# Transformer layer: two self-attention kinds, cross-attention and top-k mixture of experts

A Trainium2 kernel in raw Bass, and a series of changes to it. Each change is traced through the code, then its result is given.

The kernel runs one transformer layer as a sequence of stages, each but the last closed by `barrier`, with separate instruction streams for the sync, gpsimd, scalar, tensor and vector engines. Within a stage the engines are ordered by counting semaphores; a `Handoff` pairs a `full` and a `free` counter for a buffer, and `base` carries the counts on from earlier stages. The expert stage loops over work items: gpsimd gathers token rows into `xg`, the tensor engine transposes them and forms gate, up and down products from weights in `slots`, the vector and scalar engines build `act_t`, and gpsimd scatters `y_sb` to `d_y`. The vector engine computes the indices of item i + 1 during item i, and the PSUM banks `pt` alternate between the transposes going in and those coming out.

## The inputs

The reference program's inputs, by name, type and shape:

~~~text
x: float32 [1, 1024, 1024]
mem: float32 [1, 256, 1024]
ln_mix: float32 [1, 1024]
w_in: float32 [1, 1024, 1960]
q_norm: float32 [1, 256]
w_q_up: float32 [1, 256, 768]
kv_norm: float32 [1, 128]
w_kv_up: float32 [1, 128, 1024]
b_forget: float32 [1, 8]
g_out_mla: float32 [1, 512]
g_out_fox: float32 [1, 512]
w_o: float32 [1, 1024, 1024]
ln_cross: float32 [1, 1024]
mem_norm: float32 [1, 1024]
w_xq: float32 [1, 1024, 1024]
w_mem_kv: float32 [1, 1024, 2048]
w_xo: float32 [1, 1024, 1024]
ln_ffn: float32 [1, 1024]
w_router: float32 [1, 1024, 32]
b_router: float32 [1, 32]
w_gate_up: float32 [1, 32, 1024, 2048]
b_gate_up: float32 [1, 32, 2048]
w_down: float32 [1, 32, 1024, 1024]
b_down: float32 [1, 32, 1024]
ln_final: float32 [1024]
~~~

## The kernel

This version passes the check below. Parts that the changes do not touch are left out, as marked.

~~~python
from contextlib import ExitStack
import concourse.bass as bass
import numpy as np
from concourse import mybir
F32 = mybir.dt.float32
BF16 = mybir.dt.bfloat16
I32 = mybir.dt.int32
U32 = mybir.dt.uint32
ALU = mybir.AluOpType
ACT = mybir.ActivationFunctionType
AX = mybir.AxisListType.X
P = 128
EPS = 1e-6
MASKED = -1e30
class Handoff:
    def __init__(self, sem, name):
        self.full = sem(name + "_full")
        self.free = sem(name + "_free")
        self.base = 0
    def after(self, fills):
        later = object.__new__(Handoff)
        later.full, later.free, later.base = self.full, self.free, self.base + fills
        return later
# ... lines 24 to 43 left out
def build(nc, S, a, out):
    T, D, NT, KD, H, FW, E, CAP = S.T, S.D, S.NT, S.KD, S.H, S.FW, S.E, S.CAP
    ctx = ExitStack()
    with ctx:
        def sem(name):
            return ctx.enter_context(nc.semaphore(name))
        base = (nc.sbuf_base + 63) // 64 * 64
        class Region:
            def __init__(self, start, end):
                self.at, self.end = base + int(start * 1024), base + int(end * 1024)
            def __call__(self, name, shape, dt=F32):
                t = nc.alloc_sbuf_tensor_at(name, shape, dt, offset=self.at)
                size = int(np.prod(shape[1:])) * (2 if dt == BF16 else 4)
                self.at += (size + 63) // 64 * 64
                assert self.at <= self.end, (name, (self.at - base) / 1024)
                return t
# ... lines 60 to 173 left out
        SLOTS = 6
# ... lines 175 to 202 left out
        def scratch(name, shape, dt=F32):
            return nc.dram_tensor(name, shape, dt, kind="Internal").ap()
# ... lines 205 to 211 left out
        bank = [ctx.enter_context(nc.psum_tensor(f"bank{b}", [P, 512], F32)) for b in range(4)]
        wide = [ctx.enter_context(nc.psum_tensor(f"wide{b}", [P, 1024], F32)) for b in range(2)]
        pt = bank[0:2]
        pp = bank[2:4]
        def bank_u(g):
            return wide[0][:, g * 512:(g + 1) * 512]
        bank_c = wide[1]
        pp2 = [wide[0][:, 0:512], wide[0][:, 512:1024]]
        SCALE = [float(S.DQ) ** -0.5, float(S.DN) ** -0.5]
        A_ST = [(1, 2, S.DQ), (0, 3, S.DQ), (1, 3, S.DQ), (0, 4, S.DQ), (1, 4, P), (0, 5, P)]
        A_PT = [5, 4]
        def b_groups():
            used, plan = [0, 0], []
            for n in range(2 * NT):
                mine = []
                for g in range((n % NT) // 4 + 1):
                    b = (n + g) % 2
                    used[b] += 1
                    mine.append((g, b, used[b]))
                plan.append(mine)
            return plan, used
        B_PLAN, B_PT = b_groups()
        B_GRP1 = sum(len(g) > 1 for g in B_PLAN)
        ld = {n: sem("ld_" + n) for n in (
            "small", "mem", "w_mem_k", "w_mem_v", "w_in", "rope", "w_o", "w_xq", "w_xo",
            "w_r", "bias", "g_fin")}
        stage_end, passed = sem("stage_end"), sem("passed")
        init = sem("init")
        ENGINES = 5
        def barrier(eng, n):
            eng.drain().then_inc(stage_end, 1)
            eng.wait_ge(stage_end, ENGINES * n)
        m_ss, m_rs, m_n = sem("m_ss"), sem("m_rs"), sem("m_n")
        m_pt = [Handoff(sem, f"pt{b}") for b in range(2)]
        m_pp = [Handoff(sem, f"pp{b}") for b in range(2)]
        a_pt = [m_pt[b].after(S.MT * KD // 8) for b in range(2)]
        a_pp = [m_pp[b].after((KD // 2 + S.MT * D // 512) // 2) for b in range(2)]
# ... lines 249 to 256 left out
        def turn_in_use(b, i, k):
            return e_pt[b].base + k if isinstance(i, int) and i == 0 else e_pt[b].base + 4 * i - 2 + k
        def turn_out_use(b, i, k):
            return e_pt[b].base + 4 * i + 4 + k
        e_gu = [x_pp[b].after(2 * NT) for b in range(2)]
        a_x = Handoff(sem, "a_x")
        a_ss, a_rstd, a_lss, a_lrstd = sem("a_ss"), sem("a_rstd"), sem("a_lss"), sem("a_lrstd")
        a_xn = Handoff(sem, "a_xn")
        a_xt, a_latn, a_latt = sem("a_xt"), sem("a_latn"), sem("a_latt")
        a_pu = [Handoff(sem, f"a_pu{b}") for b in range(2)]
        a_pc = Handoff(sem, "a_pc")
        a_fz, a_fl, a_logf = sem("a_fz"), sem("a_fl"), sem("a_logf")
        a_up, a_qk = sem("a_up"), sem("a_qk")
        a_st = [Handoff(sem, f"a_st{g}") for g in range(7)]
        b_in = [Handoff(sem, f"b_in{y}") for y in range(2)]
        b_cneg = Handoff(sem, "b_cneg")
        b_s = [Handoff(sem, f"b_s{b}") for b in range(2)]
        b_nm = sem("b_nm")
        b_p = [Handoff(sem, f"b_p{b}") for b in range(2)]
        b_ptd, b_pta = sem("b_ptd"), sem("b_pta")
        c_ss, c_rstd = sem("c_ss"), sem("c_rstd")
        c_on = Handoff(sem, "c_on")
        c_x = Handoff(sem, "c_x")
        c_ot = sem("c_ot")
        x_ss, x_rstd, x_hn, x_hnt, x_qx = sem("x_ss"), sem("x_rstd"), sem("x_hn"), sem("x_hnt"), sem("x_qx")
        x_s = Handoff(sem, "x_s")
        x_nm, x_p, x_pn, x_pxt, x_ox = sem("x_nm"), sem("x_p"), sem("x_pn"), sem("x_pxt"), sem("x_ox")
        x_w = [Handoff(sem, f"x_w{b}") for b in range(2)]
        r_ss, r_rstd, r_rnt, r_idx, r_ex, r_sel = (
            sem("r_ss"), sem("r_rstd"), sem("r_rnt"), sem("r_idx"), sem("r_ex"), sem("r_sel"))
        r_rn = Handoff(sem, "r_rn")
        r_st = sem("r_st")
        r_pl = Handoff(sem, "r_pl")
        r_rank = sem("r_rank")
        r_cnt = sem("r_cnt")
        e_w = [Handoff(sem, f"e_w{c}") for c in range(SLOTS)]
        e_hot, e_ix = sem("e_hot"), sem("e_ix")
        e_idx = sem("e_idx")
        e_xg = sem("e_xg")
        e_y = Handoff(sem, "e_y")
        e_left = sem("e_left")
        e_dn = [Handoff(sem, f"e_dn{b}") for b in range(2)]
        e_xt, e_glu, e_sig, e_act, e_yt = sem("e_xt"), sem("e_glu"), sem("e_sig"), sem("e_act"), sem("e_yt")
        f_y = [Handoff(sem, f"f_y{b}") for b in range(2)]
        f_acc, f_ss, f_rstd, f_o = sem("f_acc"), sem("f_ss"), sem("f_rstd"), sem("f_o")
        f_out = [sem(f"f_out{b}") for b in range(2)]
        def apart(eng):
            eng.sem_inc(passed, 1)
        block = ctx.enter_context(nc.Block())
        def rows(w):
            return w.rearrange("(k p) n -> p k n", p=P)
        @block.sync
        def _(sp):
            def load(dst, src, s):
                sp.dma_start(dst, src).then_inc(s, 16)
            load(const[:, :], a["const"], ld["small"])
            load(mem_sb[:, :, :], a["mem"][0].rearrange("(t p) d -> p t d", p=P), ld["mem"])
# ... lines 314 to 328 left out
            def load_x(i):
                sp.wait_ge(a_x.free, i + 1)
                load(x_sb[:, :], a["x"][0, bass.ds(i * P, P), :], a_x.full)
# ... lines 332 to 371 left out
            def expert_part(c, e):
                if c < 4:
                    return a["w_gu"][bass.ds(e * 4 + c, 1), :, :, :].rearrange("a p k n -> (a p) k n")
                return a["w_dn"][bass.ds(e * 2 + c - 4, 1), :, :, :].rearrange("a p k n -> (a p) k n")
# ... lines 376 to 388 left out
            def refill(i, e):
                for c in range(SLOTS):
                    sp.wait_ge(e_w[c].free, i)
                    load(slots[c][:, :, :], expert_part(c, e), e_w[c].full)
# ... lines 393 to 409 left out
        def _(po):
            po.memset(half[:, :], -0.5).then_inc(init, 1)
            po.memset(ones[:, :], 1.0).then_inc(init, 1)
            po.memset(ones_b[:, :], 1.0).then_inc(init, 1)
            po.memset(mv[:, :], 1.0)
            po.drain()
# ... lines 416 to 418 left out
            po.tensor_copy(mv[:, :].rearrange("p (n c) -> p n c", c=4)[:, :, 0], pcol.to_broadcast([P, NT * E]))
            po.tensor_copy(ident_b[:, :], ident).then_inc(init, 1)
            po.tensor_copy(mask_b[:, :], mask).then_inc(init, 1)
            po.tensor_tensor(before_b[:, :], tri, ident, ALU.subtract).then_inc(init, 1)
            def power(dst, src, n, k):
                po.tensor_scalar(dst, src, 1.0 / n, EPS, ALU.mult, ALU.add)
                po.drain()
                return po.tensor_tensor(dst, dst, half[:, 0:k], ALU.pow)
            po.wait_ge(m_ss, S.MT)
            power(mem_ss[:, 2:2 + S.MT], mem_ss[:, 0:S.MT], D, S.MT).then_inc(m_rs, 1)
            barrier(po, 1)
            def a_latent(i):
                po.wait_ge(a_lss, i + 1)
                apart(po)
                power(st_a[:, 6:7], st_a[:, 2:3], S.QR, 1)
                power(st_a[:, 7:8], st_a[:, 3:4], S.KR, 1).then_inc(a_lrstd, 1)
            def a_pre(i):
                po.wait_ge(a_ss, i + 1)
                apart(po)
                power(st_a[:, 4:5], st_a[:, 0:1], D, 1).then_inc(a_rstd, 1)
            a_pre(0)
            with po.Fori(0, NT - 1) as i:
                a_latent(i)
                a_pre(i + 1)
            a_latent(NT - 1)
            barrier(po, 2)
            barrier(po, 3)
            with po.Fori(0, NT) as i:
                po.wait_ge(c_ss, i + 1)
                apart(po)
                power(st_c[:, 2:4], st_c[:, 0:2], FW, 2).then_inc(c_rstd, 1)
            barrier(po, 4)
            with po.Fori(0, NT) as i:
                po.wait_ge(x_ss, i + 1)
                apart(po)
                power(st_x[:, 1:2], st_x[:, 0:1], D, 1).then_inc(x_rstd, 1)
            barrier(po, 5)
            with po.Fori(0, NT) as i:
                po.wait_ge(r_ss, i + 1)
                apart(po)
                power(st_r[:, 1:2], st_r[:, 0:1], D, 1).then_inc(r_rstd, 1)
            barrier(po, 6)
            po.memset(xg[:, :, :], 0.0)
            po.drain()
            def gather(i):
                po.wait_ge(e_idx, i + 1)
                apart(po)
                for hb in range(2):
                    po.indirect_dma_start(
                        out=xg[:, hb, :], out_offset=None, in_=d_xn,
                        in_offset=bass.IndirectOffsetOnAxis(ap=gidx[:, hb:hb + 1], axis=0),
                        bounds_check=T - 1, oob_is_err=False).then_inc(e_xg, 16)
            def scatter(i):
                po.wait_ge(e_y.full, i + 1)
                apart(po)
                for hb in range(2):
                    po.indirect_dma_start(
                        out=d_y, out_offset=bass.IndirectOffsetOnAxis(ap=sidx[:, hb:hb + 1], axis=0),
                        in_=y_sb[:, hb, :], in_offset=None,
                        bounds_check=T * S.TOP - 1, oob_is_err=False).then_inc(e_y.free, 16)
            po.sem_inc(e_left, 1)
            gather(0)
            def step(i):
                gather(i + 1)
                scatter(i)
                po.wait_ge(e_y.free, 32 * (i + 1))
                po.sem_inc(e_left, 1)
            with po.Fori(0, E) as i:
                step(i)
            with po.Fori(E, S.ITEMS) as i:
                active = po.value_load(items[0:1, 2, bass.ds(i, 1)], min_val=0, max_val=1)
                with po.If(active > 0):
                    step(i)
            po.sem_inc(f_out[0], 16)
            po.sem_inc(f_out[1], 16)
            barrier(po, 7)
            with po.Fori(0, NT) as i:
                po.wait_ge(f_ss, i + 1)
                apart(po)
                power(st_fin[:, 1:2], st_fin[:, 0:1], D, 1).then_inc(f_rstd, 1)
        @block.scalar
        def _(ac):
# ... lines 501 to 505 left out
            for t in range(S.MT):
                ac.activation(mem_n[:, t, :], mem_sb[:, t, :], ACT.Copy, scale=mem_ss[:, 2 + t:3 + t]).then_inc(m_n, 1)
            barrier(ac, 1)
            for g in range(7):
# ... lines 510 to 513 left out
            def a_pre(i):
                ac.wait_ge(a_x.full, 16 * (i + 1))
                ac.activation(sq_a[:, :], x_sb[:, :], ACT.Square, accum_out=st_a[:, 0:1])
                ac.drain().then_inc(a_ss, 1)
                ac.wait_ge(a_rstd, i + 1)
                ac.wait_ge(a_xn.free, i + 1)
                ac.activation(xn[:, :], x_sb[:, :], ACT.Copy, scale=st_a[:, 4:5]).then_inc(a_xn.full, 1)
                ac.drain().then_inc(a_x.free, 1)
            def a_main(i, pre):
# ... lines 523 to 530 left out
                ac.wait_ge(a_pp[1].full, a_pp[1].base + 2 * i + 1)
                ac.activation(fq_sb[:, :], pp[1][:, :], ACT.Copy).then_inc(a_pp[1].free, 1)
                if pre:
                    a_pre(i + 1)
                ac.wait_ge(a_pp[0].full, a_pp[0].base + 2 * i + 2)
                ac.activation(fk_sb[:, :], pp[0][:, :], ACT.Copy).then_inc(a_pp[0].free, 1)
                hq = H // 2
                for g in range(2):
                    ac.wait_ge(a_pu[g].full, 2 * i + 1)
                    ac.activation(q_sb[:, hq * g:hq * (g + 1), :],
                                  bank_u(g)[:, 0:hq * S.DQ].rearrange("p (h c) -> p h c", h=hq),
                                  ACT.Copy).then_inc(a_pu[g].free, 1)
                for g in range(2):
                    ac.wait_ge(a_pu[g].full, 2 * i + 2)
                    kv = bank_u(g).rearrange("p (h c) -> p h c", h=hq)
                    ac.activation(k_sb[:, hq * g:hq * (g + 1), 0:S.DN], kv[:, :, 0:S.DN], ACT.Copy)
                    ac.activation(
                        v_mla[:, bass.ds(i, 1), hq * g * S.DV:hq * (g + 1) * S.DV].rearrange(
                            "p o (h c) -> p (o h) c", h=hq),
                        kv[:, :, S.DN:], ACT.Copy).then_inc(a_pu[g].free, 1)
                ac.drain().then_inc(a_up, 1)
                ac.wait_ge(a_pp[1].full, a_pp[1].base + 2 * i + 2)
                ac.activation(v_fox[:, bass.ds(i, 1), :].rearrange("p o c -> p (o c)"), pp[1][:, :],
                              ACT.Copy).then_inc(a_pp[1].free, 1)
                for g, (b, k, top) in enumerate(A_ST):
                    ac.wait_ge(a_st[g].free, 16 * (i + 1))
                    ac.wait_ge(a_pt[b].full, a_pt[b].base + A_PT[b] * i + k)
                    dst = (*st_q, *st_f)[g]
                    ac.activation(dst[:, :, :], pt[b][0:top, :].rearrange("p (h t) -> p h t", h=4),
                                  ACT.Copy).then_inc(a_pt[b].free, 1)
                    ac.drain().then_inc(a_st[g].full, 1)
            a_pre(0)
# ... lines 563 to 568 left out
            def b_exp(h, n):
                y, i, b = n // NT, n % NT, n % 2
                L = P * (i + 1)
                ac.wait_ge(b_nm, 2 * NT * h + n + 1)
                ac.wait_ge(b_p[b].free, NT * h + n // 2 + 1)
                src = wide[b] if y == 0 else biased[b]
                e = ac.activation(prob[b][:, 0:L], src[:, 0:L], ACT.Exp, bias=nm[:, n:n + 1], scale=SCALE[y],
                                  accum_out=rs[:, n:n + 1])
                if y == 0:
                    e.then_inc(b_s[b].free, 1)
                ac.drain().then_inc(b_p[b].full, 1)
            def b_second(h, n):
                if len(B_PLAN[n]) > 1:
                    g, b, k = B_PLAN[n][1]
                    ac.wait_ge(b_pt[b].full, b_pt[b].base + B_PT[b] * h + k)
                    m = (n % NT) - 3
                    ac.activation(prob_t[n % 2][:, 4:4 + m, :].rearrange("p k t -> p (k t)"), pt[b][:, 0:m * P],
                                  ACT.Copy).then_inc(b_pt[b].free, 1)
                    ac.drain().then_inc(b_pta, 1)
            with ac.Fori(0, H) as h:
# ... lines 589 to 614 left out
            def x_pre(i):
                ht = h_res[:, bass.ds(i, 1), :].rearrange("p o c -> p (o c)")
                ac.activation(sq_c[:, :], ht, ACT.Square, accum_out=st_x[:, 0:1])
                ac.drain().then_inc(x_ss, 1)
                ac.wait_ge(x_rstd, i + 1)
                apart(ac)
                ac.activation(hn[:, :], ht, ACT.Copy, scale=st_x[:, 1:2]).then_inc(x_hn, 1)
            def x_main(i, pre):
                for g in range(2):
                    ac.wait_ge(x_pp[g].full, x_pp[g].base + 2 * i + 1)
                    ac.activation(qx_t[:, 4 * g:4 * g + 4, :].rearrange("p k t -> p (k t)"), pp[g][:, :],
                                  ACT.Copy).then_inc(x_pp[g].free, 1)
                ac.drain().then_inc(x_qx, 1)
                ac.wait_ge(x_nm, i + 1)
# ... lines 629 to 636 left out
                for g in range(2):
                    ac.wait_ge(x_pp[g].full, x_pp[g].base + 2 * i + 2)
                    ac.activation(ox_t[:, 4 * g:4 * g + 4, :].rearrange("p k t -> p (k t)"), pp[g][:, :],
                                  ACT.Copy).then_inc(x_pp[g].free, 1)
                ac.drain().then_inc(x_ox, 1)
            x_pre(0)
# ... lines 643 to 649 left out
            def r_pre(i):
                ht = h_res[:, bass.ds(i, 1), :].rearrange("p o c -> p (o c)")
                ac.activation(sq_r[:, :], ht, ACT.Square, accum_out=st_r[:, 0:1])
                ac.drain().then_inc(r_ss, 1)
                ac.wait_ge(r_rstd, i + 1)
                ac.wait_ge(r_rn.free, i + 1)
                ac.wait_ge(r_st, 16 * (i + 1))
                apart(ac)
                ac.activation(rn[:, :], ht, ACT.Copy, scale=st_r[:, 1:2])
                ac.drain().then_inc(r_rn.full, 1)
            def r_gate(i):
                ac.wait_ge(r_idx, i + 1)
                gt = gates[:, bass.ds(i, 1), :].rearrange("p o c -> p (o c)")
                ac.activation(gt, val8[:, 0:S.TOP], ACT.Exp, bias=st_r[:, 4:5], accum_out=st_r[:, 5:6])
                ac.drain().then_inc(r_ex, 1)
# ... lines 665 to 667 left out
                r_gate(i)
            r_gate(NT - 1)
            barrier(ac, 6)
            for hd in e_dn:
                ac.sem_inc(hd.free, 1)
            ac.wait_ge(ld["bias"], 32)
            def step(i, e):
                for m in range(KD):
                    ac.wait_ge(e_glu, KD * i + m + 1)
                    ac.activation(sig[m % 2][:, :], glu[m % 2][:, :], ACT.Sigmoid, scale=1.702).then_inc(e_sig, 1)
                for m in range(KD):
                    b, k = (m // 2) % 2, m // 4 + 1
                    if m % 2 == 0:
                        ac.wait_ge(e_dn[b].full, 2 * i + k)
                    x = ac.activation(y_t[:, m, :], pp2[b][:, (m % 2) * CAP:(m % 2 + 1) * CAP], ACT.Identity,
                                      bias=b_dn[:, bass.ds(e * KD + m, 1)])
                    if m % 2 == 1:
                        x.then_inc(e_dn[b].free, 1)
                ac.drain().then_inc(e_yt, 1)
                ac.wait_ge(e_left, i + 1)
                for g in range(4):
                    b, k = g % 2, g // 2 + 1
                    ac.wait_ge(e_pt[b].full, turn_out_use(b, i, k))
                    hb, half_d = g // 2, g % 2
                    ac.activation(y_sb[:, hb, half_d * 512:(half_d + 1) * 512], pt[b][:, :],
                                  ACT.Copy).then_inc(e_pt[b].free, 1)
                ac.drain().then_inc(e_y.full, 1)
            with ac.Fori(0, E) as i:
                step(i, i)
            with ac.Fori(E, S.ITEMS) as i:
                active = ac.value_load(items[0:1, 2, bass.ds(i, 1)], min_val=0, max_val=1)
                with ac.If(active > 0):
                    e = ac.value_load(items[0:1, 0, bass.ds(i, 1)], min_val=0, max_val=E - 1)
                    step(i, e)
            barrier(ac, 7)
            with ac.Fori(0, NT // 2) as u:
                i = 2 * u
                for b in range(2):
                    ac.wait_ge(f_acc, i + b + 1)
                    ac.activation(sq_f[:, :], acc[b][:, :], ACT.Square, accum_out=st_fin[:, 0:1])
# ... lines 708 to 712 left out
        @block.tensor
        def _(pe):
            def transposes(dst, srcs, idn):
                for j, s in enumerate(srcs):
                    m = pe.transpose(dst[0:s.shape[-1], j * P:j * P + s.shape[0]], s, idn)
                return m
            def product(dst, parts):
                for k, (l, r_) in enumerate(parts):
                    m = pe.matmul(dst, l, r_, start=(k == 0), stop=(k == len(parts) - 1))
                return m
            pe.wait_ge(init, 6)
            pe.wait_ge(ld["small"], 64)
            pe.wait_ge(m_n, S.MT)
            n = 0
            for t in range(S.MT):
                for g in range(KD // 4):
                    b = n % 2
                    pe.wait_ge(m_pt[b].free, n // 2 + 1)
                    transposes(pt[b], [mem_n[:, t, (4 * g + j) * P:(4 * g + j + 1) * P] for j in range(4)],
                               ident).then_inc(m_pt[b].full, 1)
                    n += 1
# ... lines 734 to 755 left out
            def turn(i, b, k, srcs, idn):
                pe.wait_ge(a_pt[b].free, a_pt[b].base + A_PT[b] * i + k)
                return transposes(pt[b], srcs, idn).then_inc(a_pt[b].full, 1)
            def project(i, b, k, c0, c1):
                pe.wait_ge(a_pp[b].free, a_pp[b].base + 2 * i + k)
                product(pp[b][:, 0:c1 - c0], [(xt[:, kk, :], w_in[:, kk, c0:c1]) for kk in range(KD)])\
                    .then_inc(a_pp[b].full, 1)
            with pe.Fori(0, NT) as i:
# ... lines 764 to 779 left out
                for g in range(2):
                    pe.wait_ge(a_pu[g].free, 2 * i + 2)
                    product(bank_u(g), [(lat_t[:, 2, :], w_ku[:, g * 512:(g + 1) * 512])]).then_inc(a_pu[g].full, 1)
                project(i, 1, 2, S.LAT + 2 * FW, S.IN)
                pe.wait_ge(a_logf, i + 1)
                pe.wait_ge(a_pc.free, i + 1)
                product(bank_c[0:H, 0:P], [(fz[:, 5, :], tri), (rsum[:, :], ones[:, :])]).then_inc(a_pc.full, 1)
                pe.wait_ge(a_qk, i + 1)
                for g, (b, k, _) in enumerate(A_ST[0:4]):
                    src = (q_sb, k_sb)[g // 2]
# ... lines 790 to 794 left out
            def scores(h, n):
                y, i, b = n // NT, n % NT, n % 2
                L = P * (i + 1)
# ... lines 798 to 849 left out
            def x_out(i):
                pe.wait_ge(x_ox, i + 1)
                for g in range(2):
                    pe.wait_ge(x_w[g].free, i + 1)
                    product(wide[1][:, g * 512:(g + 1) * 512],
                            [(ox_t[:, k, :], w_xo[:, k, g * 512:(g + 1) * 512]) for k in range(KD)])\
                        .then_inc(x_w[g].full, 1)
            def x_body(i, before):
                pe.wait_ge(x_hn, i + 1)
                for g in range(2):
# ... lines 860 to 899 left out
            with pe.Fori(0, NT) as i:
                pe.wait_ge(r_rn.full, i + 1)
                for g in range(2):
                    pe.wait_ge(r_pt[g].free, r_pt[g].base + i + 1)
                    transposes(pt[g], [rn[:, j * P:(j + 1) * P] for j in range(4 * g, 4 * g + 4)], ident)\
                        .then_inc(r_pt[g].full, 1)
                pe.drain().then_inc(r_rn.free, 1)
                pe.wait_ge(r_rnt, i + 1)
                pe.wait_ge(r_pl.free, i + 1)
                product(pp[0][:, 0:E], [(rn_t[:, k, :], w_r[:, k, :]) for k in range(KD)]).then_inc(r_pl.full, 1)
            pe.wait_ge(r_sel, NT)
            for t in range(NT):
                m = product(pp[1][:, t * E:(t + 1) * E],
                            [(before_b[:, :], sel_b[:, t, :]), (ones_b[:, :], run_b[:, t, :])])
            m.then_inc(r_rank, 1)
            product(wide[0][:, 0:E], [(ones_b[:, :], run_b[:, NT, :])]).then_inc(r_cnt, 1)
            barrier(pe, 6)
            def e_index(i, e):
                pe.wait_ge(e_hot, i + 1)
                for hb in range(2):
                    m = product(wide[1][:, hb * 4:hb * 4 + 4],
                                [(hot[:, t, hb * P:(hb + 1) * P],
                                  mv4[:, t, bass.ds(e, 1), :].rearrange("p o c -> p (o c)")) for t in range(NT)])
                m.then_inc(e_ix, 1)
            def e_turn_in(i):
                pe.wait_ge(e_xg, 32 * (i + 1))
                for g in range(4):
                    b, k = g % 2, g // 2 + 1
                    pe.wait_ge(e_pt[b].free, turn_in_use(b, i, k))
                    transposes(pt[b], [xg[:, j % 2, (2 * g + j // 2) * P:(2 * g + j // 2 + 1) * P] for j in range(4)],
                               ident).then_inc(e_pt[b].full, 1)
            def e_turn_out(i):
                pe.wait_ge(e_yt, i + 1)
                for g in range(4):
                    b, k = g % 2, g // 2 + 1
                    pe.wait_ge(e_pt[b].free, turn_out_use(b, i, k))
                    hb, hd = g // 2, g % 2
                    transposes(pt[b], [y_t[:, 4 * hd + j, hb * P:(hb + 1) * P] for j in range(4)],
                               ident).then_inc(e_pt[b].full, 1)
            SIZES = [128, 160, 192, 224, 256]
            def by_size(rows_, body):
                def pick(sizes):
                    if len(sizes) == 1:
                        body(sizes[0])
                    else:
                        with pe.If(rows_ <= sizes[0]):
                            body(sizes[0])
                        with pe.Else():
                            pick(sizes[1:])
                pick(SIZES)
            def e_gate_up(i, m0, m1, w):
                for m in range(m0, m1):
                    c, b = m // 2, m % 2
                    if m % 2 == 0:
                        pe.wait_ge(e_w[c].full, 16 * (i + 1))
                    pe.wait_ge(e_gu[b].free, e_gu[b].base + 4 * i + m // 2 + 1)
                    for u in range(2):
                        x = product(pp[b][:, u * CAP:u * CAP + w],
                                    [(slots[c][:, k, u * CAP + (m % 2) * P:u * CAP + (m % 2 + 1) * P], xe_t[:, k, 0:w])
                                     for k in range(KD)])
                    x.then_inc(e_gu[b].full, 1)
                    if m % 2 == 1:
                        pe.drain().then_inc(e_w[c].free, 1)
            def e_down(i, w):
                for m in range(KD):
                    c, b = 4 + m // 4, (m // 2) % 2
                    if m % 4 == 0:
                        pe.wait_ge(e_w[c].full, 16 * (i + 1))
                    if m % 2 == 0:
                        pe.wait_ge(e_dn[b].free, 2 * i + m // 4 + 1)
                    x = product(pp2[b][:, (m % 2) * CAP:(m % 2) * CAP + w],
                                [(slots[c][:, k, (m % 4) * P:(m % 4 + 1) * P], act_t[:, k, 0:w]) for k in range(KD)])
                    if m % 2 == 1:
                        x.then_inc(e_dn[b].full, 1)
                    if m % 4 == 3:
                        pe.drain().then_inc(e_w[c].free, 1)
            def step(i):
                n = pe.value_load(items[0:1, 1, bass.ds(i, 1)], min_val=0, max_val=CAP)
                nxt = pe.value_load(items[0:1, 0, bass.ds(i + 1, 1)], min_val=0, max_val=E - 1)
                pe.wait_ge(e_xt, i + 1)
                by_size(n, lambda w: e_gate_up(i, 0, 5, w))
                e_index(i + 1, nxt)
                by_size(n, lambda w: e_gate_up(i, 5, 8, w))
                e_turn_in(i + 1)
                pe.wait_ge(e_act, i + 1)
                by_size(n, lambda w: e_down(i, w))
                e_turn_out(i)
            e_index(0, 0)
            e_turn_in(0)
            with pe.Fori(0, E) as i:
                step(i)
            with pe.Fori(E, S.ITEMS) as i:
                active = pe.value_load(items[0:1, 2, bass.ds(i, 1)], min_val=0, max_val=1)
                with pe.If(active > 0):
                    step(i)
            barrier(pe, 7)
        @block.vector
        def _(ve):
            def scaled(dst, src, g, k, w):
                return ve.tensor_tensor(dst, src.rearrange("p (k t) -> p k t", k=k),
                                        g.unsqueeze(2).to_broadcast([P, k, w]), ALU.mult)
            for hd in (*m_pt, *m_pp):
                ve.sem_inc(hd.free, 1)
            ve.wait_ge(ld["small"], 64)
            n = 0
# ... lines 1005 to 1028 left out
            with ve.Fori(0, NT) as i:
# ... lines 1030 to 1054 left out
                ve.wait_ge(a_pt[0].full, a_pt[0].base + A_PT[0] * i + 2)
                scaled(lat_t[:, :, :], pt[0][:, 0:3 * P], g_lat, 3, P).then_inc(a_pt[0].free, 1)
                ve.drain().then_inc(a_latt, 1)
                ci = cos[:, bass.ds(i, 1), :]
# ... lines 1059 to 1065 left out
                ve.drain()
                ve.wait_ge(a_up, i + 1)
                ve.tensor_tensor(k_sb[:, :, S.DN:], krot[:, 0:1, :].to_broadcast([P, H, S.RO]),
                                 krot[:, 1:2, :].to_broadcast([P, H, S.RO]), ALU.add)
# ... lines 1070 to 1074 left out
                ve.tensor_tensor(qp, rot[:, 0, :, :], rot[:, 1, :, :], ALU.add)
                ve.drain().then_inc(a_qk, 1)
                ve.wait_ge(a_pc.full, i + 1)
                ve.wait_ge(a_st[6].free, 16 * (i + 1))
# ... lines 1079 to 1083 left out
            def row_max(h, n):
                y, i, b = n // NT, n % NT, n % 2
                L = P * (i + 1)
# ... lines 1087 to 1095 left out
                ve.drain()
                ve.tensor_scalar(nm[:, n:n + 1], mx[:, n:n + 1], -SCALE[y], None, ALU.mult).then_inc(b_nm, 1)
                if n == 2 * NT - 1:
                    ve.drain().then_inc(b_cneg.free, 1)
            with ve.Fori(0, H) as h:
                row_max(h, 0)
                row_max(h, 1)
                for n in range(2 * NT):
# ... lines 1104 to 1115 left out
                    ve.tensor_scalar(o_sb[:, i, bass.ds(h * S.DV + y * FW, S.DV)], pp[b][:, 0:S.DV], rr[:, n:n + 1],
                                     None, ALU.mult).then_inc(b_po[b].free, 1)
            barrier(ve, 3)
            with ve.Fori(0, NT) as i:
# ... lines 1120 to 1132 left out
            def x_residual(i):
                ht = h_res[:, bass.ds(i, 1), :].rearrange("p o c -> p (o c)")
                for g in range(2):
                    ve.wait_ge(x_w[g].full, i + 1)
                    cut = slice(g * 512, (g + 1) * 512)
                    ve.tensor_tensor(ht[:, cut], ht[:, cut], wide[1][:, cut], ALU.add).then_inc(x_w[g].free, 1)
            def x_body(i, before):
                for g in range(2):
                    ve.wait_ge(x_pt[g].full, x_pt[g].base + 2 * i + 1)
# ... lines 1142 to 1170 left out
            with ve.Fori(0, NT) as i:
# ... lines 1172 to 1203 left out
                ve.reciprocal(st_r[:, 6:7], st_r[:, 5:6])
                ve.drain()
                gt = gates[:, bass.ds(i, 1), :].rearrange("p o c -> p (o c)")
                ve.tensor_scalar(gt, gt, st_r[:, 6:7], None, ALU.mult)
                ve.drain()
            keys = key[:, :, :].rearrange("p t e -> p (t e)")
            ve.wait_ge(r_rank, 1)
            ve.scalar_tensor_tensor(out=keys, in0=pp[1][:, 0:NT * E], scalar=1.0,
                                    in1=sel[:, :, :].rearrange("p t e -> p (t e)"), op0=ALU.add, op1=ALU.mult)
            ve.wait_ge(r_cnt, 1)
            ve.tensor_copy(cnt[:, :], wide[0][:, 0:E])
            ve.drain()
            ve.tensor_scalar(keys, keys, -1.0, None, ALU.add)
            ve.tensor_copy(items[:, 0, 0:E], iota[:, 0:E])
            ve.tensor_scalar(items[:, 1, 0:E], cnt[:, :], float(CAP), None, ALU.min)
            ve.memset(items[:, 2, 0:E], 1)
            ve.memset(shift[:, 0:E], 0.0)
# ... lines 1221 to 1230 left out
            NQ = S.MORE + 1
# ... lines 1232 to 1262 left out
            def one_hot(i, e, t):
                return ve.tensor_scalar(hot[:, t, :], iota, shift[:, bass.ds(i, 1)],
                                        key[:, t, bass.ds(e, 1)], ALU.add, ALU.is_equal)
            def indices(i):
                ve.wait_ge(e_ix, i + 1)
                ve.tensor_copy(ix[:, :, :], wide[1][:, 0:8].rearrange("p (h c) -> p h c", h=2))
                ve.drain()
                ve.tensor_tensor(ixt[:, :], ix[:, :, 0], ix[:, :, 1], ALU.add)
                ve.tensor_scalar(ixo[:, :], ix[:, :, 3], -float(8 * T), float(8 * T), ALU.mult, ALU.add)
                ve.drain()
                ve.tensor_tensor(gidx[:, :], ixt[:, :], ixo[:, :], ALU.add)
                ve.scalar_tensor_tensor(out=ixs[:, :], in0=ixt[:, :], scalar=float(S.TOP), in1=ix[:, :, 2],
                                        op0=ALU.mult, op1=ALU.add)
                ve.drain()
                ve.tensor_tensor(ixs[:, :], ixs[:, :], ixo[:, :], ALU.add)
                ve.drain()
            def x_copies(i):
                for g in range(4):
                    b, k = g % 2, g // 2 + 1
                    ve.wait_ge(e_pt[b].full, turn_in_use(b, i, k))
                    scaled(xe_t[:, 2 * g:2 * g + 2, :], pt[b][:, :], g_ffn[:, 2 * g:2 * g + 2], 2, CAP)\
                        .then_inc(e_pt[b].free, 1)
                ve.drain().then_inc(e_xt, 1)
            def step(i, e):
                nxt = ve.value_load(items[0:1, 0, bass.ds(i + 1, 1)], min_val=0, max_val=E - 1)
                for m in range(KD):
                    b = m % 2
                    ve.wait_ge(e_gu[b].full, e_gu[b].base + 4 * i + m // 2 + 1)
                    ve.tensor_scalar(glu[b][:, :], pp[b][:, 0:CAP], b_gu[:, bass.ds(e * 2 * KD + 2 * m, 1)], 7.0,
                                     ALU.add, ALU.min).then_inc(e_glu, 1)
                    ve.tensor_scalar(lin[b][:, :], pp[b][:, CAP:2 * CAP], b_gu[:, bass.ds(e * 2 * KD + 2 * m + 1, 1)],
                                     7.0, ALU.add, ALU.min).then_inc(e_gu[b].free, 1)
                    if m < 4:
                        one_hot(i + 1, nxt, 2 * m)
                        one_hot(i + 1, nxt, 2 * m + 1)
                    ve.drain().then_inc(e_hot, 1) if m == 3 else ve.drain()
                    ve.tensor_scalar(lin[b][:, :], lin[b][:, :], -7.0, 1.0, ALU.max, ALU.add)
                    ve.drain()
                    ve.tensor_tensor(lin[b][:, :], lin[b][:, :], glu[b][:, :], ALU.mult)
                    ve.drain()
                    ve.wait_ge(e_sig, KD * i + m + 1)
                    ve.tensor_tensor(act_t[:, m, :], lin[b][:, :], sig[b][:, :], ALU.mult)
                    if m == 5:
                        ve.wait_ge(e_left, i + 1)
                        ve.tensor_copy(sidx[:, :], ixs[:, :])
                        ve.drain()
                        indices(i + 1)
                        ve.sem_inc(e_idx, 1)
                ve.drain().then_inc(e_act, 1)
                x_copies(i + 1)
            for t in range(NT):
                one_hot(0, 0, t)
            ve.drain().then_inc(e_hot, 1)
            indices(0)
            ve.sem_inc(e_idx, 1)
            x_copies(0)
            ve.wait_ge(ld["bias"], 32)
            with ve.Fori(0, E) as i:
                step(i, i)
            with ve.Fori(E, S.ITEMS) as i:
                active = ve.value_load(items[0:1, 2, bass.ds(i, 1)], min_val=0, max_val=1)
# ... lines 1324 to 1348 left out
def kernel(**inputs):
# ... lines 1350 to 1354 left out
    S = shapes(v["x"], v["mem"], v["w_q_up"], v["w_router"], v["w_in"])
    C = _np.ascontiguousarray
    def chunks(g):
        return g.reshape(-1, P).T
    at = _np.arange(P)
    const = [_np.eye(P), at[:, None] <= at[None, :], _np.where(at[:, None] < at[None, :], MASKED, 0.0),
             _np.tile(_np.arange(S.CAP), (P, 1)), at[:, None]]
# ... lines 1362 to 1367 left out
    E, KD, D = S.E, S.KD, S.D
# ... lines 1369 to 1384 left out
    a = {n: nc.dram_tensor(f"in_{n}", w.shape, _mybir.dt.from_np(w.dtype), kind="ExternalInput").ap()
         for n, w in feed.items()}
    out = nc.dram_tensor("out_h", v["x"].shape, F32, kind="ExternalOutput").ap()
# ... lines 1388 to 1391 left out
~~~

## The check

Each version is built for the chip and then run in the instruction-level simulator with its race detector on. The run must end, and the outputs must be finite and agree with the reference within bounds. A version can fail by a data race (a PSUM bank conflict among them), a semaphore race, a deadlock, NaN or inf, wrong values, a read of memory that it has not written, or a refusal by the build. The simulator fills memory that was never written with NaN and refuses most reads of bytes that still belong to an earlier tile.

## Change 1, to the kernel above

~~~diff
--- before.py
+++ after.py
@@ -301,7 +301,7 @@
         f_acc, f_ss, f_rstd, f_o = sem("f_acc"), sem("f_ss"), sem("f_rstd"), sem("f_o")
         f_out = [sem(f"f_out{b}") for b in range(2)]
         def apart(eng):
-            eng.sem_inc(passed, 1)
+            eng.wait_ge(init, 6)
         block = ctx.enter_context(nc.Block())
         def rows(w):
             return w.rearrange("(k p) n -> p k n", p=P)
@@ -476,7 +476,6 @@
                         out=d_y, out_offset=bass.IndirectOffsetOnAxis(ap=sidx[:, hb:hb + 1], axis=0),
                         in_=y_sb[:, hb, :], in_offset=None,
                         bounds_check=T * S.TOP - 1, oob_is_err=False).then_inc(e_y.free, 16)
-            po.sem_inc(e_left, 1)
             gather(0)
             def step(i):
                 gather(i + 1)
~~~

The change makes `apart` wait for `init` to reach 6 instead of incrementing `passed`, and removes the single `sem_inc` of `e_left` that stood before `gather(0)`. Two things are to be checked: whether `init` reaches 6 without depending on any engine that calls `apart`, and whether `e_left` can reach `i + 1` for each wait on the scalar and vector engines without needing work behind that wait.

The six increments of `init` all belong to gpsimd: the writes of `half`, `ones`, `ones_b`, `ident_b`, `mask_b` and `before_b` each carry `.then_inc(init, 1)`. They stand ahead of `barrier(po, 1)` and of gpsimd's first call of `apart`. So `init` reaches 6 and that wait holds nothing up.

`e_left` is now raised only by `po.sem_inc(e_left, 1)` at the end of gpsimd's `step`, so it is 0 when `step(0)` begins. That step opens with `gather(1)`, which waits for `e_idx` at 2. The vector engine has given one increment, after `indices(0)`. Its second stands in its own `step` at `m == 5`, behind `ve.wait_ge(e_left, i + 1)`, which wants 1.

The vector engine therefore waits for gpsimd and gpsimd for the vector engine. The scalar engine's `e_left` wait would close another circle, because `scatter(0)` needs `e_y.full` from behind it. That one is not reached: the vector engine stops after six `e_glu` increments, and the scalar engine must first finish all `KD` sigmoids.

Verdict: it deadlocks.

Result: the version deadlocked.

~~~text
DeadlockException: Deadlock detected!
simulate(): machine quiescent with 7 timeline(s) still parked — deadlock:
  Core 0: DVE waits for PL, PL waits for DVE.
  The program has branches, so an instruction said to be still to come may never run.
  Core 0: DVE is stuck at I-6671 (TensorCopy, kernel.py:1306): e_left (Sem233) is 0 and must be >= 1. PL I-683 (EventSemaphore, just after kernel.py:475) would add 1, but comes 12 instructions after I-663, where PL is stuck; 1 more instruction would add to it.
  Core 0: PL is stuck at I-663 (EventSemaphore, just before kernel.py:467): e_idx (Sem229) is 1 and must be >= 2. DVE I-6685 (Drain, just before kernel.py:1290) would add 1, but comes 12 instructions after I-6671, where DVE is stuck; 1 more instruction would add to it.
[cut]
~~~

## Change 2, to the kernel above

~~~diff
--- before.py
+++ after.py
@@ -235,7 +235,7 @@
         ld = {n: sem("ld_" + n) for n in (
             "small", "mem", "w_mem_k", "w_mem_v", "w_in", "rope", "w_o", "w_xq", "w_xo",
             "w_r", "bias", "g_fin")}
-        stage_end, passed = sem("stage_end"), sem("passed")
+        stage_end = sem("stage_end")
         init = sem("init")
         ENGINES = 5
         def barrier(eng, n):
@@ -266,7 +266,7 @@
         a_pu = [Handoff(sem, f"a_pu{b}") for b in range(2)]
         a_pc = Handoff(sem, "a_pc")
         a_fz, a_fl, a_logf = sem("a_fz"), sem("a_fl"), sem("a_logf")
-        a_up, a_qk = sem("a_up"), sem("a_qk")
+        a_up, a_qk, a_fox = sem("a_up"), sem("a_qk"), sem("a_fox")
         a_st = [Handoff(sem, f"a_st{g}") for g in range(7)]
         b_in = [Handoff(sem, f"b_in{y}") for y in range(2)]
         b_cneg = Handoff(sem, "b_cneg")
@@ -282,12 +282,13 @@
         x_s = Handoff(sem, "x_s")
         x_nm, x_p, x_pn, x_pxt, x_ox = sem("x_nm"), sem("x_p"), sem("x_pn"), sem("x_pxt"), sem("x_ox")
         x_w = [Handoff(sem, f"x_w{b}") for b in range(2)]
+        x_res = sem("x_res")
         r_ss, r_rstd, r_rnt, r_idx, r_ex, r_sel = (
             sem("r_ss"), sem("r_rstd"), sem("r_rnt"), sem("r_idx"), sem("r_ex"), sem("r_sel"))
         r_rn = Handoff(sem, "r_rn")
         r_st = sem("r_st")
         r_pl = Handoff(sem, "r_pl")
-        r_rank = sem("r_rank")
+        r_rank = Handoff(sem, "r_rank")
         r_cnt = sem("r_cnt")
         e_w = [Handoff(sem, f"e_w{c}") for c in range(SLOTS)]
         e_hot, e_ix = sem("e_hot"), sem("e_ix")
@@ -301,7 +302,7 @@
         f_acc, f_ss, f_rstd, f_o = sem("f_acc"), sem("f_ss"), sem("f_rstd"), sem("f_o")
         f_out = [sem(f"f_out{b}") for b in range(2)]
         def apart(eng):
-            eng.sem_inc(passed, 1)
+            eng.wait_ge(init, 6)
         block = ctx.enter_context(nc.Block())
         def rows(w):
             return w.rearrange("(k p) n -> p k n", p=P)
@@ -476,7 +477,6 @@
                         out=d_y, out_offset=bass.IndirectOffsetOnAxis(ap=sidx[:, hb:hb + 1], axis=0),
                         in_=y_sb[:, hb, :], in_offset=None,
                         bounds_check=T * S.TOP - 1, oob_is_err=False).then_inc(e_y.free, 16)
-            po.sem_inc(e_left, 1)
             gather(0)
             def step(i):
                 gather(i + 1)
@@ -489,6 +489,8 @@
                 active = po.value_load(items[0:1, 2, bass.ds(i, 1)], min_val=0, max_val=1)
                 with po.If(active > 0):
                     step(i)
+                    po.wait_ge(e_y.free, 32 * (i + 1))
+            po.wait_ge(e_y.free, 32 * E)
             po.sem_inc(f_out[0], 16)
             po.sem_inc(f_out[1], 16)
             barrier(po, 7)
@@ -684,7 +686,7 @@
                     if m % 2 == 1:
                         x.then_inc(e_dn[b].free, 1)
                 ac.drain().then_inc(e_yt, 1)
-                ac.wait_ge(e_left, i + 1)
+                ac.wait_ge(e_y.free, 32 * i)
                 for g in range(4):
                     b, k = g % 2, g // 2 + 1
                     ac.wait_ge(e_pt[b].full, turn_out_use(b, i, k))
@@ -911,7 +913,7 @@
             for t in range(NT):
                 m = product(pp[1][:, t * E:(t + 1) * E],
                             [(before_b[:, :], sel_b[:, t, :]), (ones_b[:, :], run_b[:, t, :])])
-            m.then_inc(r_rank, 1)
+            m.then_inc(r_rank.full, 1)
             product(wide[0][:, 0:E], [(ones_b[:, :], run_b[:, NT, :])]).then_inc(r_cnt, 1)
             barrier(pe, 6)
             def e_index(i, e):
@@ -1207,7 +1209,7 @@
                 ve.tensor_scalar(gt, gt, st_r[:, 6:7], None, ALU.mult)
                 ve.drain()
             keys = key[:, :, :].rearrange("p t e -> p (t e)")
-            ve.wait_ge(r_rank, 1)
+            ve.wait_ge(r_rank.full, 1)
             ve.scalar_tensor_tensor(out=keys, in0=pp[1][:, 0:NT * E], scalar=1.0,
                                     in1=sel[:, :, :].rearrange("p t e -> p (t e)"), op0=ALU.add, op1=ALU.mult)
             ve.wait_ge(r_cnt, 1)
@@ -1303,7 +1305,7 @@
                     ve.wait_ge(e_sig, KD * i + m + 1)
                     ve.tensor_tensor(act_t[:, m, :], lin[b][:, :], sig[b][:, :], ALU.mult)
                     if m == 5:
-                        ve.wait_ge(e_left, i + 1)
+                        ve.wait_ge(e_y.free, 32 * i)
                         ve.tensor_copy(sidx[:, :], ixs[:, :])
                         ve.drain()
                         indices(i + 1)
~~~

The change replaces the scalar and vector waits on `e_left` with waits for `e_y.free` at `32 * i`, makes `apart` wait on `init`, and adjusts the semaphores. Two things are to be checked: whether `e_y.free` at `32 * i` means that the previous scatter has finished with `y_sb` and `sidx`, and whether every such wait, the first included, can be met without a circular dependence.

Each `scatter` issues two DMAs that add 16 each to `e_y.free`, 32 per item. The Trainium skill (DMA: Bandwidth & Descriptors) says that the full increment means the data has landed. `scatter(i)` waits for `e_y.full` at i + 1, which the scalar engine raises behind `ac.wait_ge(e_y.free, 32 * i)`. The vector engine's copy into `sidx` precedes `ve.drain().then_inc(e_act, 1)`, and `e_down(i)`, `e_yt` and that same `e_y.full` follow it. At both waits `scatter(i)` has added nothing, so 32 * i consists of every earlier scatter in full, and `y_sb` and `sidx` are free.

For item 0 the threshold is 0. For item i, gpsimd's `step(i - 1)` needs `e_idx` at i + 1, which is one increment before the loop plus one from each vector step 0 to i - 1. Then `scatter(i - 1)` needs `e_y.full` at i, from scalar step i - 1. Nothing behind either wait of item i is needed. The added `32 * E` is what E scatters give, and `apart` waits for six increments that gpsimd makes in its opening lines.

Verdict: it passes the check.

Result: the version passed the check.

## Change 3, on top of change 2

~~~diff
--- before.py
+++ after.py
@@ -295,9 +295,9 @@
         e_idx = sem("e_idx")
         e_xg = sem("e_xg")
         e_y = Handoff(sem, "e_y")
-        e_left = sem("e_left")
         e_dn = [Handoff(sem, f"e_dn{b}") for b in range(2)]
         e_xt, e_glu, e_sig, e_act, e_yt = sem("e_xt"), sem("e_glu"), sem("e_sig"), sem("e_act"), sem("e_yt")
+        e_zero = sem("e_zero")
         f_y = [Handoff(sem, f"f_y{b}") for b in range(2)]
         f_acc, f_ss, f_rstd, f_o = sem("f_acc"), sem("f_ss"), sem("f_rstd"), sem("f_o")
         f_out = [sem(f"f_out{b}") for b in range(2)]
@@ -430,12 +430,10 @@
             barrier(po, 1)
             def a_latent(i):
                 po.wait_ge(a_lss, i + 1)
-                apart(po)
                 power(st_a[:, 6:7], st_a[:, 2:3], S.QR, 1)
                 power(st_a[:, 7:8], st_a[:, 3:4], S.KR, 1).then_inc(a_lrstd, 1)
             def a_pre(i):
                 po.wait_ge(a_ss, i + 1)
-                apart(po)
                 power(st_a[:, 4:5], st_a[:, 0:1], D, 1).then_inc(a_rstd, 1)
             a_pre(0)
             with po.Fori(0, NT - 1) as i:
@@ -446,17 +444,14 @@
             barrier(po, 3)
             with po.Fori(0, NT) as i:
                 po.wait_ge(c_ss, i + 1)
-                apart(po)
                 power(st_c[:, 2:4], st_c[:, 0:2], FW, 2).then_inc(c_rstd, 1)
             barrier(po, 4)
             with po.Fori(0, NT) as i:
                 po.wait_ge(x_ss, i + 1)
-                apart(po)
                 power(st_x[:, 1:2], st_x[:, 0:1], D, 1).then_inc(x_rstd, 1)
             barrier(po, 5)
             with po.Fori(0, NT) as i:
                 po.wait_ge(r_ss, i + 1)
-                apart(po)
                 power(st_r[:, 1:2], st_r[:, 0:1], D, 1).then_inc(r_rstd, 1)
             barrier(po, 6)
             po.memset(xg[:, :, :], 0.0)
@@ -481,8 +476,6 @@
             def step(i):
                 gather(i + 1)
                 scatter(i)
-                po.wait_ge(e_y.free, 32 * (i + 1))
-                po.sem_inc(e_left, 1)
             with po.Fori(0, E) as i:
                 step(i)
             with po.Fori(E, S.ITEMS) as i:
~~~

The change removes `e_left`, the gpsimd wait on `e_y.free` at the end of `step`, and the `apart` calls before `power` in every stage but the last, and declares `e_zero`. Two things are to be checked: whether the remaining waits keep each scatter complete before `y_sb` and `sidx` are rewritten or the next scatter issues, and whether `power` still reads its statistics only after the scalar engine has written them.

The scalar engine passes `ac.wait_ge(e_y.free, 32 * i)` before it writes `y_sb`, and the drain after those copies raises `e_y.full` to i + 1, for which `scatter(i)` waits. So `scatter(i)` issues only after both DMAs of every earlier item have added their 16. The vector engine waits for the same 32 * i before it copies into `sidx`, ahead of its `e_act` increment, on which `e_down(i)`, `y_sb` and `scatter(i)` all depend. `gather(i + 1)` needs `e_idx` at i + 2, raised after that wait and after `x_copies(i)`. The last scatter of the first loop is held by `po.wait_ge(e_y.free, 32 * E)`, and each extra item by the wait inside its `If`.

Before `power`, the waits on `a_ss`, `a_lss`, `c_ss`, `x_ss` and `r_ss` all stay. In `a_pre`, `x_pre` and `r_pre` the scalar engine raises its counter by a drain after the `accum_out` write. In the version it starts from, `apart` waited for `init` at 6, which gpsimd itself supplied ahead of `barrier(po, 1)`. That wait ordered nothing against any other engine.

Verdict: it passes the check.

Result: the version passed the check.

## Change 4, to the kernel above

~~~diff
--- before.py
+++ after.py
@@ -671,10 +671,21 @@
             for hd in e_dn:
                 ac.sem_inc(hd.free, 1)
             ac.wait_ge(ld["bias"], 32)
-            def step(i, e):
+            def rows_back(i):
+                ac.wait_ge(e_left, i + 1)
+                for g in range(4):
+                    b, k = g % 2, g // 2 + 1
+                    ac.wait_ge(e_pt[b].full, turn_out_use(b, i, k))
+                    hb, half_d = g // 2, g % 2
+                    ac.activation(y_sb[:, hb, half_d * 512:(half_d + 1) * 512], pt[b][:, :],
+                                  ACT.Copy).then_inc(e_pt[b].free, 1)
+                ac.drain().then_inc(e_y.full, 1)
+            def step(i, e, before):
                 for m in range(KD):
                     ac.wait_ge(e_glu, KD * i + m + 1)
                     ac.activation(sig[m % 2][:, :], glu[m % 2][:, :], ACT.Sigmoid, scale=1.702).then_inc(e_sig, 1)
+                    if m == 1 and before is not None:
+                        rows_back(before)
                 for m in range(KD):
                     b, k = (m // 2) % 2, m // 4 + 1
                     if m % 2 == 0:
@@ -684,21 +695,16 @@
                     if m % 2 == 1:
                         x.then_inc(e_dn[b].free, 1)
                 ac.drain().then_inc(e_yt, 1)
-                ac.wait_ge(e_left, i + 1)
-                for g in range(4):
-                    b, k = g % 2, g // 2 + 1
-                    ac.wait_ge(e_pt[b].full, turn_out_use(b, i, k))
-                    hb, half_d = g // 2, g % 2
-                    ac.activation(y_sb[:, hb, half_d * 512:(half_d + 1) * 512], pt[b][:, :],
-                                  ACT.Copy).then_inc(e_pt[b].free, 1)
-                ac.drain().then_inc(e_y.full, 1)
-            with ac.Fori(0, E) as i:
-                step(i, i)
+            step(0, 0, None)
+            with ac.Fori(1, E) as i:
+                step(i, i, i - 1)
+            rows_back(E - 1)
             with ac.Fori(E, S.ITEMS) as i:
                 active = ac.value_load(items[0:1, 2, bass.ds(i, 1)], min_val=0, max_val=1)
                 with ac.If(active > 0):
                     e = ac.value_load(items[0:1, 0, bass.ds(i, 1)], min_val=0, max_val=E - 1)
-                    step(i, e)
+                    step(i, e, None)
+                    rows_back(i)
             barrier(ac, 7)
             with ac.Fori(0, NT // 2) as u:
                 i = 2 * u
@@ -716,9 +722,10 @@
                 for j, s in enumerate(srcs):
                     m = pe.transpose(dst[0:s.shape[-1], j * P:j * P + s.shape[0]], s, idn)
                 return m
-            def product(dst, parts):
+            def product(dst, parts, n=None):
+                n = n or len(parts)
                 for k, (l, r_) in enumerate(parts):
-                    m = pe.matmul(dst, l, r_, start=(k == 0), stop=(k == len(parts) - 1))
+                    m = pe.matmul(dst, l, r_, start=(k == 0), stop=(k == n - 1))
                 return m
             pe.wait_ge(init, 6)
             pe.wait_ge(ld["small"], 64)
@@ -973,25 +980,31 @@
                         x.then_inc(e_dn[b].full, 1)
                     if m % 4 == 3:
                         pe.drain().then_inc(e_w[c].free, 1)
-            def step(i):
+            def step(i, before):
                 n = pe.value_load(items[0:1, 1, bass.ds(i, 1)], min_val=0, max_val=CAP)
                 nxt = pe.value_load(items[0:1, 0, bass.ds(i + 1, 1)], min_val=0, max_val=E - 1)
                 pe.wait_ge(e_xt, i + 1)
-                by_size(n, lambda w: e_gate_up(i, 0, 5, w))
+                if before is None:
+                    by_size(n, lambda w: e_gate_up(i, 0, 5, w))
+                else:
+                    by_size(n, lambda w: e_gate_up(i, 0, 2, w))
+                    e_turn_out(before)
+                    by_size(n, lambda w: e_gate_up(i, 2, 5, w))
                 e_index(i + 1, nxt)
                 by_size(n, lambda w: e_gate_up(i, 5, 8, w))
                 e_turn_in(i + 1)
-                pe.wait_ge(e_act, i + 1)
                 by_size(n, lambda w: e_down(i, w))
-                e_turn_out(i)
             e_index(0, 0)
             e_turn_in(0)
-            with pe.Fori(0, E) as i:
-                step(i)
+            step(0, None)
+            with pe.Fori(1, E) as i:
+                step(i, i - 1)
+            e_turn_out(E - 1)
             with pe.Fori(E, S.ITEMS) as i:
                 active = pe.value_load(items[0:1, 2, bass.ds(i, 1)], min_val=0, max_val=1)
                 with pe.If(active > 0):
-                    step(i)
+                    step(i, None)
+                    e_turn_out(i)
             barrier(pe, 7)
         @block.vector
         def _(ve):
@@ -1301,14 +1314,14 @@
                     ve.tensor_tensor(lin[b][:, :], lin[b][:, :], glu[b][:, :], ALU.mult)
                     ve.drain()
                     ve.wait_ge(e_sig, KD * i + m + 1)
-                    ve.tensor_tensor(act_t[:, m, :], lin[b][:, :], sig[b][:, :], ALU.mult)
+                    ve.tensor_tensor(act_t[:, m, :], lin[b][:, :], sig[b][:, :], ALU.mult).then_inc(e_act, 1)
                     if m == 5:
                         ve.wait_ge(e_left, i + 1)
                         ve.tensor_copy(sidx[:, :], ixs[:, :])
                         ve.drain()
                         indices(i + 1)
                         ve.sem_inc(e_idx, 1)
-                ve.drain().then_inc(e_act, 1)
+                ve.drain()
                 x_copies(i + 1)
             for t in range(NT):
                 one_hot(0, 0, t)
~~~

The change moves `e_turn_out` and the scalar copies into `y_sb` to the next expert's step, increments `e_act` per `act_t` chunk, and drops the tensor engine's `e_act` wait. Two things are to be checked: whether the `e_pt` use counts still match the order of transposes and copies on all engines, and whether each `act_t` chunk is written before `e_down` reads it.

On each bank, above the base, `e_turn_in(0)` is uses 1 and 2, `e_turn_in(i + 1)` is 4i + 3 and 4i + 4, and `e_turn_out(i)` is 4i + 5 and 4i + 6. Step i now runs `e_turn_out(i - 1)` and then `e_turn_in(i + 1)`, so the uses still rise one by one. `rows_back(i - 1)` follows the scalar engine's sigmoid for m = 1, which needs only chunks 0 and 1, issued before `e_turn_out(before)`. Its wait, `e_left` at i, is met by the initial increment and gpsimd steps 0 to i - 2.

`e_down(i)` follows `e_turn_in(i + 1)`. There g = 2 waits for `e_pt[0].free` at base + 4i + 4. Use 1 needs no release, so this needs 4i + 3 releases, the last of them for the g = 0 transposes of the same call. The vector engine gives that one in `x_copies(i + 1)`, after all `KD` multiplies into `act_t` and `ve.drain()`. By the Trainium skill (TensorE: Matmul & The Clock Gate) matmuls start in program order, so `e_down` reads finished chunks.

Verdict: it passes the check.

Result: the version passed the check.

## Change 5, on top of change 4

~~~diff
--- before.py
+++ after.py
@@ -968,6 +968,9 @@
                     if m % 2 == 1:
                         pe.drain().then_inc(e_w[c].free, 1)
             def e_down(i, w):
+                def act(k):
+                    pe.wait_ge(e_act, KD * i + k + 1)
+                    return act_t[:, k, 0:w]
                 for m in range(KD):
                     c, b = 4 + m // 4, (m // 2) % 2
                     if m % 4 == 0:
@@ -975,7 +978,8 @@
                     if m % 2 == 0:
                         pe.wait_ge(e_dn[b].free, 2 * i + m // 4 + 1)
                     x = product(pp2[b][:, (m % 2) * CAP:(m % 2) * CAP + w],
-                                [(slots[c][:, k, (m % 4) * P:(m % 4 + 1) * P], act_t[:, k, 0:w]) for k in range(KD)])
+                                ((slots[c][:, k, (m % 4) * P:(m % 4 + 1) * P], act_t[:, k, 0:w] if m else act(k))
+                                 for k in range(KD)), KD)
                     if m % 2 == 1:
                         x.then_inc(e_dn[b].full, 1)
                     if m % 4 == 3:
~~~

The change makes `e_down` pass `product` a generator that, for the first output chunk, waits for `e_act` at `KD * i + k + 1` before each matmul reads `act_t`. Two things are to be checked: whether each wait is issued ahead of the matmul that reads chunk `k` and covers its write, and whether `act_t` is not overwritten for the next item before `e_down` has read it.

`product` draws one pair from `parts` and issues its matmul before drawing the next, so for m = 0 `act(k)` puts `pe.wait_ge(e_act, KD * i + k + 1)` on the queue directly ahead of matmul k. The argument `KD` keeps `stop` on the last k. The vector engine attaches one increment to each `ve.tensor_tensor(act_t[:, m, :], ...)`, `KD` per item in order of m. The write of chunk k of item i is therefore increment KD * i + k + 1, and it counts on completion. Output chunks from m = 1 on come later on the same queue, after all `KD` waits have passed.

The next write of `act_t[:, 0, :]` belongs to vector step i + 1, behind its wait for `e_gu[0].full` at base + 4(i + 1) + 1. Each item's gate and up products give four increments per bank, so that count needs chunk 0 of `e_gate_up(i + 1, ...)`. The tensor engine issues it after `e_down(i)`, and its matmuls start and complete in program order. Every read of `act_t` for item i has ended by then.

Verdict: it passes the check.

Result: the version passed the check.

## Change 6, on top of change 5

~~~diff
--- before.py
+++ after.py
@@ -1318,14 +1318,14 @@
                     ve.tensor_tensor(lin[b][:, :], lin[b][:, :], glu[b][:, :], ALU.mult)
                     ve.drain()
                     ve.wait_ge(e_sig, KD * i + m + 1)
-                    ve.tensor_tensor(act_t[:, m, :], lin[b][:, :], sig[b][:, :], ALU.mult).then_inc(e_act, 1)
+                    ve.tensor_tensor(act_t[:, m, :], lin[b][:, :], sig[b][:, :], ALU.mult)
                     if m == 5:
                         ve.wait_ge(e_left, i + 1)
                         ve.tensor_copy(sidx[:, :], ixs[:, :])
                         ve.drain()
                         indices(i + 1)
                         ve.sem_inc(e_idx, 1)
-                ve.drain()
+                ve.drain().then_inc(e_act, 1)
                 x_copies(i + 1)
             for t in range(NT):
                 one_hot(0, 0, t)
~~~

The change moves the `e_act` increment from each `act_t` multiply to the vector engine's drain after the `m` loop in `step`. Two things are to be checked: whether the `act_t` chunk that `e_down` reads is complete when its wait passes, and whether `e_act` can reach `KD * i + k + 1` for every `k` without the vector engine needing later work from the tensor engine.

`ve.drain().then_inc(e_act, 1)` stands after the loop over m, so the first increment of `e_act` comes when all `KD` multiplies of item 0 are complete. The first wait of `e_down(0)`, for k = 0, is for 1. Once it passes, every chunk of `act_t` has been written, so the data is complete.

The counts are another matter. A vector step now gives one increment, while `act(k)` still asks for KD * i + k + 1. For i = 0 and k = 1 the threshold is 2, and `e_act` stands at 1 after vector step 0. The second increment comes at the end of vector step 1.

That step starts with a wait for `e_gu[0].full` at base + 5. Item 0's even chunks 0, 2, 4 and 6 gave four increments. The fifth belongs to `e_gate_up` in the tensor engine's step 1, behind `e_down(0)`. So the tensor engine waits in `e_down(0)` for vector step 1, and vector step 1 waits for the tensor engine to leave `e_down(0)`. The scalar engine stays behind them at `e_dn[0].full`, whose first increment needs that product finished.

Verdict: it deadlocks.

Result: the version deadlocked.

~~~text
DeadlockException: Deadlock detected!
simulate(): machine quiescent with 48 timeline(s) still parked — deadlock:
  core 0 I-1296: parked on SemWait { wait: SyncWait { sync_type: semaphore, id: 234, ant_name: Some("e_dn0_full"), wait_mode: sem_ge_imm, wait_value: Some(1), wait_reg: None }, receive_overhead_ns: 8 }
  core 0 I-1297: parked on DeviceAcquire { device: Engine { engine: Activation, component: WAIT_STAGE }, role: OTHER, parts: DeviceParts { mask: 65535, mode: 0 } }
  core 0 I-1299: parked on DeviceAcquire { device: Engine { engine: Activation, component: WAIT_STAGE }, role: OTHER, parts: DeviceParts { mask: 65535, mode: 0 } }
  core 0 I-1300: parked on DeviceAcquire { device: Engine { engine: Activation, component: WAIT_STAGE }, role: OTHER, parts: DeviceParts { mask: 65535, mode: 0 } }
[cut]
~~~
